# A change to a kernel

A Trainium2 kernel in raw Bass. Each change is traced through the code before it is run; then its result is given, and at the end why.

## The inputs

From the reference program:

~~~python
D_MODEL = 1024
BATCH = 1
SEQ = 512
DEPTH = 1
DEC_BATCH = 8
DEC_SEQ = 4
PAST_LEN = 4096
PAGE_SIZE = 128
HEAD_DIM = 64
Q_BLOCK = 128
NSA_HEADS = 8
NSA_KV_GROUPS = 2
NSA_HPG = NSA_HEADS // NSA_KV_GROUPS
CMP_LEN = 32
CMP_STRIDE = 16
CMP_HIDDEN = 2 * HEAD_DIM
SLC_LEN = 64
SLC_TOPN = 16
SLC_Q_BLOCK = 64
NSA_WIN = 512
FORCE_BONUS = 1.0e4
RWKV_HEADS = 8
RWKV_W = RWKV_HEADS * HEAD_DIM
R_DECAY = 64
R_ICLR = 64
R_GATE = 128
SHIFT_W = 3 * RWKV_W + R_DECAY + R_ICLR + R_GATE
GN_EPS = 64e-5
DIL_CONFIGS = ((128, 1), (512, 4), (2048, 16))
DIL_HPG = 4
DIL_HEADS = DIL_HPG * len(DIL_CONFIGS)
DIL_W = DIL_HEADS * HEAD_DIM
FF_HIDDEN = -(-8 * D_MODEL // (3 * 256)) * 256
NSA_Q = NSA_HEADS * HEAD_DIM
NSA_KV = 2 * NSA_KV_GROUPS * HEAD_DIM
NSA_GATE = 3 * NSA_HEADS
IN_SPLITS = (NSA_Q, NSA_KV, NSA_KV, NSA_KV, NSA_GATE, SHIFT_W, DIL_W, DIL_W, DIL_W, 3 * D_MODEL)
IN_W = sum(IN_SPLITS)
DEEPNORM_ALPHA = (2 * DEPTH) ** 0.25
DEEPNORM_BETA = (8 * DEPTH) ** -0.25
~~~

The reference program's inputs, by name, type and shape:

~~~text
x_prompt: float32 [1, 512, 1024]
x_sample: float32 [8, 4, 1024]
cache_nsa_cmp: float32 [1, 320, 2, 2, 128, 64]
cache_nsa_slc: float32 [1, 320, 2, 2, 128, 64]
cache_nsa_win: float32 [1, 8, 2, 2, 512, 64]
state_rwkv: float32 [1, 8, 8, 64, 64]
state_rwkv_shift: float32 [1, 8, 1, 1792]
cache_dil0: float32 [1, 8, 2, 4, 128, 64]
cache_dil1: float32 [1, 8, 2, 4, 512, 64]
cache_dil2: float32 [1, 8, 2, 4, 2048, 64]
page_table: int32 [8, 32]
c_prompt: float32 [1, 1024]
c_sample: float32 [8, 1024]
w_ada: float32 [1, 1024, 6144]
b_ada: float32 [1, 6144]
w_in: float32 [1, 1024, 8472]
phi_w1: float32 [1, 2, 32, 64, 128]
phi_pe: float32 [1, 2, 32, 64]
phi_w2: float32 [1, 2, 128, 64]
rw_mu: float32 [1, 1792]
rw_w0: float32 [1, 512]
rw_w2: float32 [1, 64, 512]
rw_a0: float32 [1, 512]
rw_a2: float32 [1, 64, 512]
rw_g2: float32 [1, 128, 512]
rw_kk: float32 [1, 512]
rw_ka: float32 [1, 512]
rw_rk: float32 [1, 8, 64]
rw_gn_g: float32 [1, 512]
rw_gn_b: float32 [1, 512]
w_br_a: float32 [1, 512, 1024]
w_br_b: float32 [1, 512, 1024]
w_br_c: float32 [1, 256, 1024]
w_o: float32 [1, 1024, 1024]
ln1_g: float32 [1, 1024]
ln1_b: float32 [1, 1024]
ln2_g: float32 [1, 1024]
ln2_b: float32 [1, 1024]
w_ffn1: float32 [1, 1024, 5632]
w_ffn2: float32 [1, 2816, 1024]
~~~

## The kernel

This version passes the check below. Parts that the changes do not touch are left out, as marked.

~~~python
import math
from contextlib import ExitStack
import numpy as np
import concourse.bass as bass
from concourse import mybir
P = 128
D = 1024
KD = D // P
SEQ = 512
DB, DT = 8, 4
NS = DB * DT
NT = SEQ + NS
# ... lines 13 to 297 left out
        elif n in self.gates:
# ... lines 299 to 437 left out
def cache_pieces(a):
    pieces = []
    for name, w, heads, rows, cut in (("dil2", 2048, 8, 1, 28), ("dil1", 512, 8, 4, 4), ("win", 512, 4, 4, 4), ("dil0", 128, 8, 16, 1)):
        src = a["cache_nsa_win" if name == "win" else f"cache_{name}"][0].rearrange("b v h t d -> (b v h) (t d)")
        dst = a[f"o_{name}_s"][0].rearrange("b v h t d -> (b v h) (t d)")
        for r in range(0, DB * heads, rows):
            pieces.append(tuple(x.rearrange("r (c n) -> r c n", c=cut) for x in (
                dst[r:r + rows, 0:(w - DT) * HD], src[r:r + rows, DT * HD:w * HD])))
    return pieces
def shift_caches(eng, proj, a, copied):
    pieces = cache_pieces(a)
    first, last = 15, len(proj.tiles) - 2
    for i, (dst, src) in enumerate(pieces):
        n = first + i * (last - first) // len(pieces)
# ... lines 452 to 1103 left out
class Compression:
# ... lines 1105 to 1107 left out
    def __init__(self, nc, a, m, ctx):
# ... lines 1109 to 1129 left out
        m["R"] = self.first = first = sb("R", [P, 4, 2, 1024])
# ... lines 1131 to 1133 left out
        self.R = lambda w: first[:, (w % 6 + 2) % 4] if w % 6 < 4 else second[:, w % 6 - 4]
# ... lines 1135 to 1145 left out
        self.got = [sem(f"got{i}") for i in range(self.NR)]
# ... lines 1147 to 1158 left out
    def pool(self, pool):
# ... lines 1160 to 1162 left out
        for w, (s, c) in enumerate(self.work):
# ... lines 1164 to 1168 left out
            for h in range(2):
                pool.indirect_dma_start(
                    out=self.R(w)[:, h, :], out_offset=None, in_=src,
                    in_offset=bass.IndirectOffsetOnAxis(ap=self.m["idx"][:, c, 2 * s + h:2 * s + h + 1], axis=0),
                ).then_inc(self.got[w % self.NR], 16)
# ... lines 1174 to 1195 left out
    def arrived(self, w):
        return 32 * (w // self.NR + 1)
    def tensor(self, pe):
        m, pT, pH, pK, hid, w2 = self.m, self.pT, self.pH, self.pK, self.hid, self.w2
        def turn(w):
            s, c = self.work[w]
            pe.wait_ge(self.got[w % self.NR], self.arrived(w))
            k = self.mark[w]
            for h in range(self.nhalf(s)):
                r = self.rows(h)
                x = self.R(w)[:, h, :] if h < 2 else self.Rp[0:r, c % 2, :]
# ... lines 1207 to 1374 left out
class Dilated:
# ... lines 1376 to 1402 left out
    def arrived(self, i):
        return 16 * 16 * (i // self.NB + 1)
# ... lines 1405 to 1494 left out
    def vector(self, dve):
# ... lines 1496 to 1537 left out
        for i, (g, v, p) in enumerate(self.order):
            x = self.kv[:, i % self.NB, :]
            acc = o[:, g, :, :]
            pieces = [(x.rearrange("p (j d) -> p j d", d=HD)[:, 4 * j:4 * j + 4], 4 * j, 4) for j in range(8)] if g == 0 else [(cut(x, 8), 8 * p, 8)]
            if p == 0:
                pieces.append((new[:, g, v], self.NEW, 4))
            for j, (y, k, n) in enumerate(pieces):
# ... lines 1545 to 1547 left out
                if j == 0:
                    dve.wait_ge(self.here[i % self.NB], self.arrived(i))
# ... lines 1550 to 2310 left out
def prompt_attention(nc, a, m):
# ... lines 2312 to 2325 left out
    with ExitStack() as ctx:
        sem, sb, ps = (f(nc, ctx, "pat") for f in (sem_maker, sb_maker, ps_maker))
        sb("early", [P, 6 * 1024 + 128])
        early = m["R"][:, :, :, :].rearrange("p i h n -> p (i h n)")
# ... lines 2330 to 2639 left out
class SampleAttention:
    R = 11
    NK = 8
    def __init__(self, nc, a, m, ctx):
# ... lines 2644 to 2649 left out
        self.ringB = sb("ringB", [P, self.R - 7, 2048])
# ... lines 2651 to 2655 left out
        self.bm = sb("bm", [P, 2, 512])
        self.pT = sb("pT", [P, 3, 512])
        self.pw = sb("pw", [P, 2, 512])
        self.pn = sb("pn", [NS, 4, P])
        self.sc_ = sb("sc", [P, 2, NC_S])
        self.imp, self.score = sb("imp", [P, 2, NBLK]), sb("score", [P, 2, NBLK])
        self.top = sb("top", [P, 2, 16])
        self.st = sb("st", [P, 2, 8])
        self.mx, self.sum = sb("mx", [P, 2, 9]), sb("sum", [P, 2, 9])
        self.pK, self.pS, self.pO, self.pM = ps("pK", [P, 3, 512]), ps("pS", [P, 2, 512]), ps("pO", [P, 512]), ps("pM", [P, 2, 512])
        (self.qz, self.qdd, self.biases, self.turned, self.evd, self.eva, self.scored, self.taken, self.cs, self.cx, self.ce, self.cp,
         self.ci, self.cik, self.cg, self.co, self.selected, self.ns, self.wx, self.we, self.wv, self.mxd, self.ex, self.nt, self.nk,
         self.vd, self.fin, self.ft, self.ch, self.kfree, self.vfree, self.wkfree, self.wvfree, self.m0, self.m1, self.a1) = (sem(s) for s in (
             "qz", "qdd", "biases", "turned", "evd", "eva", "scored", "taken", "cs", "cx", "ce", "cp", "ci", "cik", "cg", "co", "selected",
             "ns", "wx", "we", "wv", "mxd", "ex", "nt", "nk", "vd", "fin", "ft", "ch", "kfree", "vfree", "wkfree", "wvfree", "m0", "m1", "a1"))
        self.got = [m["got_keys0"] if i == 4 else sem(f"got{i}") for i in range(self.R)]
        sets = [("K", 0, 0), ("K", 0, 1), ("K", 1, 0), ("V", 0, 0), ("K", 1, 1), ("V", 0, 1), ("V", 1, 0), ("V", 1, 1)]
        self.pieces = [("wk", 0, 0), ("wk", 1, 0), ("wv", 0, 0), ("wv", 1, 0)]
        self.pieces += [(x, 4 * g + b, h) for x, g, h in sets for b in range(4)]
        self.place = {p: i for i, p in enumerate(self.pieces)}
        self.steps = [("C1", 0)] + [("WK", b) for b in range(4)] + [("C2", 0)] + [("WK", b) for b in range(4, 8)]
        self.steps += [("C3", 0), ("WS", 0)] + [("K", 0, b) for b in range(4)] + [("C4", 0), ("WS", 1), ("NS", 0)]
        for u in range(1, 16):
            self.steps += [("K", u, b) for b in range(4)] + [("S", u - 1)]
            if u in (2, 3):
                self.steps.append(("WX", u - 2))
            if u in (3, 4):
                self.steps.append(("WV", u - 3))
            if u >= 10:
                self.steps += [("X", u - 10)] + ([("V", u - 11)] if u >= 11 else [])
        self.steps += [("S", 15), ("X", 6), ("V", 5), ("X", 7), ("V", 6)]
        for v in range(8, 16):
            self.steps += [("X", v), ("V", v - 1)] + ([("F", 0)] if v == 9 else [])
        self.steps += [("V", 15), ("F", 1)]
        keys = [x for x in self.steps if x[0] in ("WK", "K")]
        self.key = {x: i for i, x in enumerate(keys)}
        self.turns = [x for x in self.steps if x[0] in ("WK", "K", "C2", "WX", "X")]
        self.turn = {x: i for i, x in enumerate(self.turns)}
        self.scores = {x: i for i, x in enumerate([x for x in self.steps if x[0] in ("WS", "S")])}
    def slot(self, piece):
        i = self.place[piece] % self.R
        if i >= self.R - 2:
            return self.ringC[i - self.R + 2]
        if i == 4:
            return self.m["keys0"][:, :]
        return self.m["ringA"][:, i] if i < 4 else self.ringB[:, i - 5]
    def by_act(self, x):
        return x[0] in ("WK", "K", "X") and x[-1] % 2 == 1
    def evacuated(self, eng, k):
        x = self.turns[k]
        if self.by_act(x):
            eng.wait_ge(self.eva, len([y for y in self.turns[:k + 1] if self.by_act(y)]))
        else:
            eng.wait_ge(self.evd, len([y for y in self.turns[:k + 1] if not self.by_act(y)]))
    def arrived(self, piece):
        i = self.place[piece]
        return 32 * len([j for j in range(4, i + 1) if j % self.R == i % self.R])
    def out(self, g):
        return self.pS[:, 0] if g else self.pO
    def unit(self, u):
        return u // 8, u // 4 % 2, u % 4
    def pool(self, pool):
        a, idx = self.a, self.m["idx"]
        src = a["cache_nsa_slc"][0].rearrange("n v g (c l) d -> (n v g c) (l d)", l=16)
        pool.memset(self.QD[:, :, :], 0.0).then_inc(self.qz, 1)
        pool.memset(self.QP[:, :, :, :], 0.0).then_inc(self.qz, 1)
        for i, (x, b, h) in enumerate(self.pieces):
            if i < 5:
                continue
            if i == self.R - 2:
                pool.wait_ge(self.cs, 1)
            elif i == self.R - 1:
                pool.wait_ge(self.co, 1)
            if i >= self.R:
                y, c, k = self.pieces[i - self.R]
                if y == "wk":
                    pool.wait_ge(self.wkfree, c + 1)
                elif y == "wv":
                    pool.wait_ge(self.wvfree, c + 1)
                elif y == "K":
# ... lines 2736 to 2744 stand in the diff
    def sync(self, sp):
        for dst, src in ((self.wbias, self.a["c_wbias"]), (self.base, self.a["c_base"])):
            for r in range(2):
                sp.dma_start(dst[:, r * 256:(r + 1) * 256].rearrange("p (t c) -> p t c", t=2),
                             src.rearrange("p (t r c) -> p r t c", r=2, t=2)[:, r]).then_inc(self.biases, 16)
    def tensor(self, pe):
        m, QD, KT, pK, pS, pM, ident = self.m, self.QD, self.KT, self.pK, self.pS, self.pM, self.m["ident"]
        pO = self.out
        def bank(x):
            k = self.turn[x]
            if k >= 3:
                self.evacuated(pe, k - 3)
            return pK[:, k % 3]
        pe.wait_ge(m["sna_in"], 16 * SAMPLE_LOADS)
        for x in self.steps:
            if x[0] == "C1":
                pe.wait_ge(self.qdd, 2)
                for g in range(2):
                    for b in range(4):
                        i = pe.matmul(pM[32 * b:32 * b + 32, 0, 256 * g:256 * g + NC_S], QD[:, 4 * g + b, :], m["kcT"][:, 4 * g + b, 0:NC_S], start=True, stop=True)
                i.then_inc(self.cs, 1)
            elif x[0] == "C2":
                o = bank(x)
                pe.wait_ge(self.cp, 1)
                for g in range(2):
                    for h in range(2):
                        n = min(P, NC_S - h * P)
                        i = pe.transpose(o[0:n, (2 * g + h) * P:(2 * g + h + 1) * P], self.sc_[:, g, h * P:h * P + n], ident[:, :])
                i.then_inc(self.turned, 1)
            elif x[0] == "C3":
                self.evacuated(pe, self.turn[("C2", 0)])
                pe.wait_ge(self.m0, 1)
                for g in range(2):
                    for h in range(2):
                        n = min(P, NC_S - h * P)
                        i = pe.matmul(pM[:, 0, g * NBLK:(g + 1) * NBLK], self.pw[0:n, g, h * P:(h + 1) * P], m["ovl"][0:n, h, :], start=(h == 0), stop=(h == 1))
                i.then_inc(self.ci, 1)
                for g in range(2):
                    for b in range(4):
                        for h in range(2):
                            n = min(P, NC_S - h * P)
                            i = pe.matmul(pM[32 * b:32 * b + 32, 1, g * P:(g + 1) * P], self.pw[0:n, g, h * P + 32 * b:h * P + 32 * b + 32], m["vc"][0:n, 4 * g + b, h, :],
                                          start=(h == 0), stop=(h == 1))
                i.then_inc(self.co, 1)
            elif x[0] == "C4":
                pe.wait_ge(self.cik, 1)
                for g in range(2):
                    i = pe.matmul(pM[:, 0, 256 + g * NBLK:256 + (g + 1) * NBLK], m["same"][:, :], self.imp[:, g, :], start=True, stop=True)
                i.then_inc(self.cg, 1)
            elif x[0] == "NS":
                pe.wait_ge(self.m0, 2)
                for g in range(2):
                    for j in range(2):
                        i = pe.matmul(pM[:, 0, 128 + 256 * j + 32 * g + 2:128 + 256 * j + 32 * g + 34], QD[:, 4 * g:4 * g + 4, :].rearrange("p b c -> p (b c)"), m["KN"][:, j, :],
                                      start=True, stop=True)
                i.then_inc(self.ns, 1)
            elif x[0] in ("WK", "K"):
                o = bank(x)
                if x[0] == "WK":
                    b = x[1]
                    if b == 0:
                        pe.wait_ge(m["win_in"][0], 16 * DB)
                    src = self.slot(("wk", b // 4, 0)).rearrange("p (b g x) -> p b g x", b=4, g=GRP)[:, b % 4]
                    l0 = 0
                else:
                    g, h, lq = self.unit(x[1])
                    piece = ("K", 4 * g + x[2], h)
                    if lq == 0:
                        pe.wait_ge(self.got[self.place[piece] % self.R], self.arrived(piece))
                    src = self.slot(piece).rearrange("p (g x) -> p g x", g=GRP)
                    l0 = 4 * lq
                for j in range(4):
                    c0 = (l0 + 2 * (j % 2)) * HD
                    i = pe.transpose(o[:, j * P:(j + 1) * P], src[:, j // 2, c0:c0 + P], ident[:, :])
                i.then_inc(self.turned, 1)
                if x[0] == "WK" and x[1] % 4 == 3:
                    pe.wait_ge(self.turned, self.turn[x] + 1)
                    pe.sem_inc(self.wkfree, 1)
                elif x[0] == "K" and x[1] % 4 == 3:
                    pe.wait_ge(self.turned, self.turn[x] + 1)
# ... lines 2825 to 2877 left out
            elif x[0] == "V":
# ... lines 2879 to 2883 left out
                if t == 0:
                    for b in range(4):
                        piece = ("V", 4 * g + b, h)
                        pe.wait_ge(self.got[self.place[piece] % self.R], self.arrived(piece))
# ... lines 2888 to 3018 left out
                    c(dve.tensor_tensor(score[:, g, :], pM[:, 0, 256 + g * NBLK:256 + (g + 1) * NBLK], m["forced"][:, :], ALU.add))
                dve.sem_inc(self.m0, 1)
                for g in range(2):
                    for r in range(2):
                        c(dve.max(top[:, g, 8 * r:8 * r + 8], score[:, g, :]))
                        c(dve.match_replace(score[:, g, :], top[:, g, 8 * r:8 * r + 8], score[:, g, :], -BIG))
                    c(dve.tensor_scalar(selb[:, g, :], score[:, g, :], -0.5 * BIG, -BIG, ALU.is_gt, ALU.mult))
                dve.sem_inc(self.selected, 1)
                dve.wait_ge(self.biases, 64)
                masks(0)
            elif x[0] == "NS":
                dve.wait_ge(self.ns, 1)
                for g in range(2):
                    o = pM[:, 0, 130 + 32 * g:162 + 32 * g]
                    c(dve.tensor_tensor(sw[:, g, 512:512 + NS], o, m["nb"][:, 0, g, :], ALU.add))
                    dve.tensor_reduce(st[:, g, 2:3], sw[:, g, :], AX, ALU.max, negate=True).then_inc(self.wx, 1)
                    o = pM[:, 0, 386 + 32 * g:418 + 32 * g]
                    c(dve.scalar_tensor_tensor(s[:, g, PAST:PAST + NS], o, selb[:, g, NBLK - 1:NBLK], m["nb"][:, 1, g, :], ALU.add, ALU.add))
                    if g:
                        dve.sem_inc(self.m0, 1)
                    c(dve.tensor_reduce(mx[:, g, 8:9], s[:, g, PAST:PAST + NS], AX, ALU.max))
            elif x[0] == "WS":
                n = self.scores[x]
                dve.wait_ge(self.biases, 64)
                dve.wait_ge(self.scored, n + 1)
                c(dve.tensor_tensor(sw[:, x[1], 0:512].rearrange("p (r c) -> p r c", r=2), scores, self.wbias[:, :].rearrange("p (r c) -> p r c", r=2), ALU.add))
                dve.sem_inc(self.taken, 1)
            elif x[0] == "S":
                n = self.scores[x]
                g, h, lq = self.unit(x[1])
                k = x[1] % 8
                if x[1] == 8:
                    masks(1)
                dve.wait_ge(self.scored, n + 1)
                r = slice(k * 512, (k + 1) * 512)
                c(dve.scalar_tensor_tensor(s[:, g, r].rearrange("p (r c) -> p r c", r=2), scores, m["ctab"][:, k:k + 1],
                                           bm[:, h, :].rearrange("p (r c) -> p r c", r=2), ALU.add, ALU.add))
                dve.sem_inc(self.taken, 1)
                c(dve.tensor_reduce(mx[:, g, k:k + 1], s[:, g, r], AX, ALU.max))
                if k == 7:
                    dve.tensor_reduce(st[:, g, 5:6], mx[:, g, :], AX, ALU.max, negate=True).then_inc(self.mxd, 1)
            elif x[0] == "WV":
                g = x[1]
                c(dve.reciprocal(st[:, g, 3:4], st[:, g, 3:4]))
                c(dve.tensor_tensor(st[:, g, 4:5], st[:, g, 3:4], gd[:, g, 2:3], ALU.mult))
                dve.wait_ge(self.wvfree, g + 1)
                c(dve.scalar_tensor_tensor(self.osum[:, g, :], pM[:, 1, 256 + g * P:256 + (g + 1) * P], st[:, g, 4:5], self.osum[:, g, :], ALU.mult, ALU.add))
                dve.sem_inc(self.m1, 1)
            elif x[0] == "F":
                g = x[1]
                dve.wait_ge(self.ex, 8 * g + 8)
                c(dve.tensor_reduce(st[:, g, 6:7], self.sum[:, g, :], AX, ALU.add))
                c(dve.reciprocal(st[:, g, 6:7], st[:, g, 6:7]))
                c(dve.tensor_tensor(st[:, g, 7:8], st[:, g, 6:7], gd[:, g, 1:2], ALU.mult))
                dve.wait_ge(self.vd, 8 * g + 8)
                dve.scalar_tensor_tensor(self.osum[:, g, :], self.out(g)[:, 0:P], st[:, g, 7:8], self.osum[:, g, :], ALU.mult, ALU.add).then_inc(self.fin, 1)
                dve.wait_ge(self.ft, g + 1)
                self.place_out(dve.tensor_copy, g, 0).then_inc(self.m1, 1)
            if x[0] == "X" and x[1] % 8 == 0:
                g = x[1] // 8
                dve.wait_ge(self.nt, 3 + g)
                dve.tensor_copy(self.pn[:, 2 + g, :], pM[0:NS, 0, (2 + g) * P:(3 + g) * P]).then_inc(self.nk, 1)
def sample_attention(nc, a, m):
    with ExitStack() as ctx:
        sna = SampleAttention(nc, a, m, ctx)
        with nc.Block() as block:
            @block.sync
            def _(sp):
                sna.sync(sp)
                branch_weights(sp, a, m["w0"], 0, m["w0_in"])
            @block.gpsimd
            def _(pool):
                sna.pool(pool)
            @block.tensor
            def _(pe):
                sna.tensor(pe)
            @block.scalar
            def _(act):
                sna.scalar(act)
            @block.vector
# ... lines 3099 to 3105 stand in the diff
            return ctx.enter_context(nc.sbuf_tensor(name, shape, dt))
        m = {
            "w0": nc.alloc_sbuf_tensor_at("w0", [P, 10 * P], F32, offset=W0_AT),
            "keys0": nc.alloc_sbuf_tensor_at("keys0", [P, 2048], F32, offset=KEYS_AT),
            "ident": sb("ident", [P, P]), "headones": sb("headones", [P, P]),
            "prm": sb("prm", [P, NPROW]), "gateP": sb("gateP", [P, 4, 24]),
            "cT": sb("cT", [P, KD, 32]),
            "modT": sb("modT", [P, MODT, 1 + DB]),
        }
        for name in ("copied", "shift_rows_out", "token_rows_out", "sample_state_out", "prompt_state_out", "y_out0", "w0_in"):
            m[name] = ctx.enter_context(nc.semaphore(name))
        with ExitStack() as mixer:
            m["obT"] = mixer.enter_context(nc.sbuf_tensor("obT", [P, 4, NT], F32))
            with ExitStack() as first:
                for name in ("hh", "hl"):
                    m[name] = first.enter_context(nc.sbuf_tensor(name, [P, KD, NT], F32R))
                for phase in FIRST:
                    phase(nc, a, m)
            for name, chunks in (("oaT", 4), ("ocT", 2)):
                m[name] = mixer.enter_context(nc.sbuf_tensor(name, [P, chunks, NT], F32))
            with ExitStack() as nsa:
                m["hT"] = nsa.enter_context(nc.sbuf_tensor("hT", [P, KD, NT], F32))
                m["kcT"] = nsa.enter_context(nc.sbuf_tensor("kcT", [P, DB + 1, 256], F32))
                m["vc"] = nsa.enter_context(nc.sbuf_tensor("vc", [P, DB + 1, 2, P], F32))
                m["idx"] = nsa.enter_context(nc.sbuf_tensor("idx", [P, 4, 2 * DB], I32))
                m["pat_q"], m["pat_in"] = (nsa.enter_context(nc.semaphore(n)) for n in ("pat_q", "pat_in"))
                for phase in NSA[:1]:
                    phase(nc, a, m)
                for name, shape in (("ringA", [P, 4, 2048]), ("qd", [P, HPG, NS]), ("qx", [P, HPG, NS]), ("gd", [P, 2, 3]), ("cbias", [P, NC_S]), ("same", [P, P]),
                                    ("forced", [P, NBLK]), ("ctab", [P, 8]), ("nb", [P, 2, 2, NS]), ("ovl", [P, 2, NBLK]),
                                    ("KN", [P, 2, NS]), ("VN", [NS, 2, P])):
                    m[name] = nsa.enter_context(nc.sbuf_tensor(name, shape, F32))
                m["sna_in"] = nsa.enter_context(nc.semaphore("sna_in"))
                m["got_keys0"] = nsa.enter_context(nc.semaphore("got_keys0"))
                m["win_in"] = [nsa.enter_context(nc.semaphore(f"win_in{v}")) for v in range(2)]
                for phase in NSA[1:]:
                    phase(nc, a, m)
            trunk(nc, a, m)
        finish(nc, a, m)
def finish(nc, a, m):
    with nc.Block() as block:
        @block.sync
        def _(sp):
            sp.wait_ge(m["copied"], 16 * len(cache_pieces(a)))
            sp.wait_ge(m["token_rows_out"], 16 * NEW_ROW_STORES)
FIRST = [conditioning, project_and_mix]
NSA = [compress_and_dilate, prompt_attention, sample_attention]
def constants():
    c = {}
    c["ident"] = np.eye(P, dtype=np.float32)
    c["headones"] = np.kron(np.eye(2), np.ones((HD, HD))).astype(np.float32)
    c["reset"] = np.tile((np.arange(SEQ) % CH != 0).astype(np.float32), (P, 1))
    s, t = np.arange(P)[:, None] % CH, np.arange(CH)[None, :]
    mk = [((s // (2 * n) == t // (2 * n)) & (s // n % 2 == 0) & (t // n % 2 == 1)) for n in (1, 2, 4, 8, 16, 32)]
    mk += [s < t, s <= t, (s // 2 == t // 2) & (s % 2 == 1) & (t % 2 == 0), s == t]
    c["masks"] = np.stack(mk).astype(np.float32)
    c["lane"] = (np.arange(P, dtype=np.int32) % 8).reshape(P, 1)
    rel = np.arange(P)[:, None] - np.arange(SEQ)[None, :] + SEQ - P
    ok = [rel >= 0] + [(rel >= 0) & (rel <= w) & (rel % d == 0) for w, d in DIL]
    c["dist"] = np.stack([np.where(o, rel, BIG) for o in ok]).astype(np.float32)
    rel = np.arange(SEQ).reshape(4, P, 1) - (16 * np.arange(32) + 31)
    c["distc"] = np.where(rel >= 0, rel, BIG).astype(np.float32)
    r = np.arange(P)
    q, slope = r // 4 % 4, np.array(slopes(8))[r // 16 % 2 * 4 + r % 4]
    c["cbias"] = (-slope[:, None] * (PAST + q[:, None] - 16 * np.arange(NC_S) - 31)).astype(np.float32)
    c["same"] = (r[:, None] // 4 == r[None, :] // 4).astype(np.float32)
    w, j = np.arange(2 * P)[:, None] * 16, np.arange(NBLK)[None, :] * 64
    c["ovl"] = ((w < j + 64) & (w + 31 >= j)).astype(np.float32)
    c["forced"] = np.tile(1e4 * np.isin(np.arange(NBLK), (0, NBLK - 2, NBLK - 1)), (P, 1)).astype(np.float32)
    x = (4 * np.arange(P)[None, :] + np.arange(4)[:, None]).ravel()
    rel = 512 + q[:, None] - x[None, :]
    c["wbias"] = np.where((rel >= 0) & (rel <= 512), -slope[:, None] * rel, -BIG).astype(np.float32)
    c["base"] = (slope[:, None] * (16 * np.arange(P)[None, None, :] + np.arange(4)[None, :, None]).reshape(1, -1)).astype(np.float32)
    c["ctab"] = (slope[:, None] * (2048 * (np.arange(8) // 4) + 4 * (np.arange(8) % 4) - PAST)[None, :]).astype(np.float32)
    b, n = np.arange(NS) // DT, np.arange(NS) % DT
    nb = np.empty((P, 2, 2, NS))
    for g in range(2):
        ok = (b[None, :] == 4 * g + r[:, None] // 32) & (n[None, :] <= q[:, None])
        nb[:, 0, g] = np.where(ok, -slope[:, None] * (q[:, None] - n[None, :]), -BIG)
        nb[:, 1, g] = np.where(ok, slope[:, None] * n[None, :], -BIG)
# ... lines 3186 to 3230 left out
~~~

## The check

Each version is built for the chip and then run in the instruction-level simulator with its race detector on. The run must end, and the outputs must be finite and agree with the reference within bounds. A version can fail by a data race, a semaphore race, a deadlock, NaN or inf, wrong values, a read of memory that it has not written, or a refusal by the build. The simulator fills memory that was never written with NaN and refuses most reads of bytes that still belong to an earlier tile.

## Change 1, to the kernel above

~~~diff
--- before.py
+++ after.py
@@ -2736,9 +2736,11 @@
                     pool.wait_ge(self.kfree, 8 * (c // 4) + 4 * k + c % 4 + 1)
                 else:
                     pool.wait_ge(self.vfree, 2 * (c // 4) + k + 1)
-            if i >= 6:
-                pool.wait_ge(self.got[(i - 2) % self.R], self.arrived(self.pieces[i - 2]))
             for g in range(GRP):
+                if i >= 6 and g == 0:
+                    pool.wait_ge(self.got[(i - 2) % self.R], self.arrived(self.pieces[i - 2]))
+                elif i >= 5 and g == 1:
+                    pool.wait_ge(self.got[(i - 1) % self.R], self.arrived(self.pieces[i - 1]) - 16)
                 pool.indirect_dma_start(out=self.slot((x, b, h))[:, g * 1024:(g + 1) * 1024], out_offset=None, in_=src,
                                         in_offset=bass.IndirectOffsetOnAxis(ap=idx[:, g + (2 if x == "V" else 0), 2 * b + h:2 * b + h + 1], axis=0),
                                         ).then_inc(self.got[i % self.R], 16)
@@ -3099,7 +3101,7 @@
             def _(dve):
                 sna.vector(dve)
 W0_AT = 224128
-KEYS_AT = 215808
+KEYS_AT = 215936
 def build(nc, a):
     with ExitStack() as ctx:
         def sb(name, shape, dt=F32):
~~~

### Trace

1. Hunks.
   - Hunk 1, `SampleAttention.pool`: the full wait on piece i-2 moves inside the `g` loop, at g == 0. A new wait at g == 1, for i >= 5, takes `self.got[(i - 1) % self.R]` at `arrived(...) - 16`. Semaphores `self.got[0]` to `self.got[10]`; ring slots unchanged.
   - Hunk 2: `KEYS_AT` goes from 215808 to 215936, moving `keys0` [P, 2048] F32.

2. Space for `keys0`. It takes 2048 * 4 = 8192 bytes per partition. The old range is 215808..224000, the new one 215936..224128. `W0_AT = 224128`, so `keys0` ends exactly where `w0` begins. `w0` takes 10 * 128 * 4 = 5120 and ends at 229248, below 224 KiB = 229376. The start is a multiple of 4. The move is upward, so allocations growing from below gain 128 bytes. Users name it through `self.m["keys0"]`, so the address follows. Hunk 2 breaks nothing.

3. Was an ordering lost with the moved wait? Formerly the pool ran `if i >= 6: pool.wait_ge(self.got[(i - 2) % self.R], ...)` before the g loop. Now it runs as the first statement at g = 0, before the same first DMA. The release waits (`kfree`, `vfree`, `wkfree`, `wvfree`, `cs`, `co`) still stand ahead of the loop. Slot reuse is as well guarded as before, and the DMA operands are untouched.

4. Counts. R = 11 and there are 4 + 32 = 36 pieces. `arrived` counts j from 4 to i with the same residue, times 32.
   - i = 5: g = 0 has no wait; g = 1 waits `got[4]` >= 32 - 16 = 16.
   - i = 6: g = 0 waits `got[4]` >= 32; g = 1 waits `got[5]` >= 16.
   - i = 16: g = 0 waits `got[3]` (piece 14, residue 3, j = 14 only since j starts at 4) >= 32; g = 1 waits `got[4]` (piece 15, j = 4, 15) >= 64 - 16 = 48.
   - i = 35: g = 0 waits `got[0]` (piece 33, j = 11, 22, 33) >= 96; g = 1 waits `got[1]` (piece 34, j = 12, 23, 34) >= 80.

5. Can a wait never be met? For i >= 6, both halves of piece i-1 were issued one loop trip earlier on this same queue and need no later pool instruction. Piece 4's loads are in left-out lines, but the kept wait at i = 6 and the tensor engine's wait need 32 from the same semaphore, more than 16. No deadlock appears.

6. Which increments can meet the g = 1 wait? At i = 6 the pool has issued:
   - piece 5, g = 0: `.then_inc(self.got[5], 16)`;
   - piece 5, g = 1: `.then_inc(self.got[5], 16)`;
   - piece 6, g = 0.

   The wait is `got[5] >= 16`, while the semaphore can reach 32 from two DMAs, both possibly still in flight. No wait between piece 5's halves concerns `got[5]`: its g = 1 wait is on `got[4]`, and the g = 0 wait of i = 6 is on `got[4]` again. Thus 16 can come from the first half, the second half, or a mixture of per-engine +1s.

7. Does queue order decide which? The Trainium skill's DMA page says DMAs through one engine are not ordered at completion, and warns that two DMAs in flight sharing a semaphore can satisfy an intermediate threshold before the earlier one has fully landed. Both issue from the pool, which is not an exception. The threshold 16 therefore does not identify the g = 0 half.

8. Do earlier rounds add to the ambiguity? At i = 16, `got[4]` has its first 32 settled, since the i = 6 wait required it. Only piece 15's two halves remain unsettled, and 48 lies between them. The same ambiguity recurs on each trip for i >= 6.

9. Would data be harmed? The g = 1 wait only throttles issue. Readers still use full counts: `pe.wait_ge(self.got[...], self.arrived(piece))`. Values and slot reuse do not depend on which half met the wait, so wrong data or a memory race does not follow.

10. Weighing. Space, release waits, counts and liveness close. What remains is a wait at a half count with two unordered increments on one semaphore, first at i = 6 (at i = 5 it depends on unseen loads). The printed full-count DMA waits never stop between two in-flight increments. Forecast: the race detector reports a semaphore race on `got`. The main doubt is whether the detector treats one pool queue's completions as ordered, in which case the version would pass.

Verdict before the run: it fails with a semaphore race (chance of passing: 35 in 100).

### Result

The version failed with a semaphore race.

~~~text
SemaphoreRace: Pool (I-15859) waits for semaphore $149 sna_got5 >= 16, which can be met by Pool (I-15848) (incremented it to 16) and also by Pool (I-15852) (incremented it to 32): on hardware the wait may pass after either.
~~~

## Trying a fix

Step 6 found this: `sna_got5 >= 16` is its i = 6 wait, and I-15848 and I-15852 are piece 5's two halves. The repair can count both halves: dropping `- 16` does, keeps three halves in flight at most, and needs no semaphore that left-out users of `got` would have to follow.

~~~diff
--- before.py
+++ after.py
@@ -2741,5 +2741,5 @@
                     pool.wait_ge(self.got[(i - 2) % self.R], self.arrived(self.pieces[i - 2]))
                 elif i >= 5 and g == 1:
-                    pool.wait_ge(self.got[(i - 1) % self.R], self.arrived(self.pieces[i - 1]) - 16)
+                    pool.wait_ge(self.got[(i - 1) % self.R], self.arrived(self.pieces[i - 1]))
                 pool.indirect_dma_start(out=self.slot((x, b, h))[:, g * 1024:(g + 1) * 1024], out_offset=None, in_=src,
                                         in_offset=bass.IndirectOffsetOnAxis(ap=idx[:, g + (2 if x == "V" else 0), 2 * b + h:2 * b + h + 1], axis=0),
~~~

Every g = 1 wait now takes the full 32 per round, so both increments are counted, and the next round on that semaphore is issued later by the same pool. The awaited halves are already issued, so no deadlock follows for i >= 6. At i = 5 the wait needs piece 4 complete, whose loads are left out but likely precede this phase. A second fault hidden behind the race, such as one from `KEYS_AT`, remains a small risk. Chance of passing: 93 in 100.

The patched version passed the check.

The run confirms that a full count at `g == 1` removes the race and that the version ends; it was not run on a chip. `KEYS_AT = 215936` was run only together with hunk 1, so its part was not tested alone. The patch cures the fault with more order than needed: it gives up the overlap of piece i-1's second half with piece i's second half. From i = 6 the `g == 0` wait repeats the previous trip's. That piece 4's loads come earlier was a guess at left-out lines.

## Why change 1 failed

When a wait is still to be met by increments of DMAs, an increment that it does not count is safe only when it is ordered after the wait or after the increments counted. At `sna_got5 >= 16` neither holds for piece 5's second half: the pool issues it before the wait, and nothing orders its increments after all of the first half's. For the second point the trace rests on the Trainium skill's DMA page. Before the change, the wait on piece i-2 took its full count, so it left out no increment issued so far.

On a chip the early pass is real, but the printed code shows no damaged data. At most it changes when the second half is issued; that was not run.

The trace in hindsight. Steps 6 and 7 decided it and hold. The recounts hold: 16 at i = 5, 32 and 16 at i = 6, 32 and 48 at i = 16, 96 and 80 at i = 35; `keys0` ends at 224128 and `w0` at 229248. The pass of the patched version, which keeps hunk 2, agrees with step 2.

Step 5 rested in part on left-out lines for piece 4's loads. Step 10's remark on the printed full-count waits also leans on left-out issuing lines for the other classes. Its open doubt is settled for this wait: the detector does not treat the increments of piece 5's two halves, issued on one Pool queue, as ordered.

To carry over. When a change waits on an intermediate count of a DMA semaphore, list every increment on it that is ordered neither after the wait nor after the increments it means to count: if they add up to more than the threshold and two or more of them may still be in flight, the count identifies none of those, even from one queue. Wait for the full count of these, give each DMA that must be told apart its own semaphore, or order each uncounted increment after the wait or after the counted ones.
